# A change to a kernel

A Trainium2 kernel in raw Bass. Each change is traced through the code before it is run; then its result is given, and at the end why.

## The inputs

From the reference program:

~~~python
D_MODEL = 1024
BATCH = 1
SEQ = 256
DEPTH = 2
HEAD_DIM = 64
BLOCK = 128
A_HEADS = 8
A_KV_HEADS = 2
WINDOW = 128
B_HEADS = 8
FOX_BIAS_INIT = 3.0
C_HEADS = 8
IDX_HEADS = 4
IDX_DIM = 64
DSA_TOPK_MAX = 256
D_HEADS = 8
MLA_Q_RANK = 256
MLA_KV_RANK = 128
MLA_NOPE = 64
MLA_ROPE = 32
MLA_V = 64
ROPE_THETA = 10000.0
N_EXPERTS = 16
N_GROUPS = 4
EXPERTS_PER_GROUP = N_EXPERTS // N_GROUPS
TOPK_GROUPS = 1
TOPK_EXPERTS = 2
D_FF_EXPERT = 512
LN_EPS = 1e-5
RMS_EPS = 1e-6
ALPHA = (2 * DEPTH) ** 0.25
BETA = (8 * DEPTH) ** -0.25
N_EVEN = (DEPTH + 1) // 2
N_ODD = DEPTH // 2
MIX_WIDTH = A_HEADS * HEAD_DIM + B_HEADS * HEAD_DIM
EVEN_SIZES = (A_HEADS * HEAD_DIM, A_KV_HEADS * HEAD_DIM, A_KV_HEADS * HEAD_DIM,
              B_HEADS * HEAD_DIM, B_HEADS * HEAD_DIM, B_HEADS * HEAD_DIM, B_HEADS)
EVEN_VALUE_SLOTS = (2, 5)
ODD_VALUE_SLOTS = (2,)
N_SUB = 3
HALF_STEP = 0.5
D_FF = 2816
CONV_WIDTH = 4
EPS = 1e-6
LRU_WIDTH = D_MODEL
LRU_HEADS = 8
LRU_C = 8.0
def setup_inputs(seed=0):
    out = dict(first_inputs(seed))
    for name, value in second_inputs(seed + 1).items():
        if name != "x":
            out[name + "_2"] = value
    return out
def setup_inputs(seed=0):
    import zlib
    import numpy as np
    out = dict(_drawn_inputs(seed))
    spreads = {}
    factors = {'even_b_f': 40.008,
     'even_sinks': 2.713,
     'odd_q_norm': 8.0,
     'odd_kv_norm': 8.0,
     'lru_ba_2': 8.0,
     'lru_bx_2': 8.0,
     'ssd_conv_b_2': 3.327,
     'ssd_d_2': 3.231,
     'mlstm_conv_b_2': 2.97,
     'mlstm_norm_g_2': 2.886,
     'mlstm_skip_2': 4.309}
    for name, (base, spread) in spreads.items():
        noise = np.random.default_rng([zlib.crc32(name.encode()), seed]).standard_normal(out[name].shape)
        drawn = base * np.exp(spread * noise) if base else spread * noise
        out[name] = jnp.asarray(drawn.astype(out[name].dtype))
    for name, factor in factors.items():
        out[name] = (out[name] * factor).astype(out[name].dtype)
    return out
~~~

## The kernel

This version passes the check below. Parts that the changes do not touch are left out, as marked.

~~~python
from contextlib import ExitStack
import numpy as np
import concourse.bass as bass
from concourse import mybir
ALU = mybir.AluOpType
ACT = mybir.ActivationFunctionType
F32 = mybir.dt.float32
F32R = mybir.dt.float32r
AX = mybir.AxisListType
P = 128
T = 256
TT = T // P
# ... lines 13 to 15 left out
MW = P + T
# ... lines 17 to 54 left out
EVEN_IN, ODD_IN, HYB_IN = 2312, 1380, 4624
PW = 768
PC = 256
EVEN_SPANS = [(0, 256), (256, 1024), (1024, 1792), (1792, 2304)]
HYB_SPANS = [(1024, 1792), (1792, 2560), (4096, 4624), (2560, 3328), (3328, 4096), (0, 768), (768, 1024)]
C_ID, C_NEGW, C_NEGC, C_CAUS, C_TRIT, C_BD, C_COS, C_SIN, C_TIE, NCONST = np.cumsum(
# ... lines 61 to 63 left out
class Stage:
    def __init__(self, name, kind, n, u, cb, ub, v2, me):
# ... lines 66 to 69 left out
        self.pieces, self.used, self.n_proj, self.before = [], [], 0, None
# ... lines 71 to 90 left out
def constants():
# ... lines 92 to 106 left out
    c[:, C_COS:C_COS + 32] = np.cos(ang).reshape(TT, P, 16).transpose(1, 0, 2).reshape(P, 32)
    c[:, C_SIN:C_SIN + 32] = np.sin(ang).reshape(TT, P, 16).transpose(1, 0, 2).reshape(P, 32)
# ... lines 109 to 135 left out
def make_plan(a):
    items, plan = [], []
    def project(r, w, spans=None):
# ... lines 139 to 143 left out
        r.n_proj = len(r.pieces)
# ... lines 145 to 150 left out
    for name in STAGES:
# ... lines 152 to 183 left out
        for p in range(len(r.pieces)):
# ... lines 185 to 187 left out
            used += -(-r.pieces[p][3] // P) if name in ("hyb", "mlstm") and p < r.n_proj else 1
# ... lines 189 to 197 left out
    for r, after in zip(work, work[1:]):
        after.before = r
    for r, after in zip(plan, plan[1:]):
        r.scaled_by_pool = r.kind in ("even", "moe", "odd") and after.kind in ("even", "moe", "odd")
    return items, plan, v2
def program(nc, a, out):
    items, plan, v2_end = make_plan(a)
    with ExitStack() as ctx:
        sems = {}
        def S(name):
            if name not in sems:
                sems[name] = ctx.enter_context(nc.semaphore(name))
            return sems[name]
# ... lines 211 to 217 left out
        CON = sb("CON", [P, NCONST])
# ... lines 219 to 234 left out
        WGH, WGL = (sb(n, [P, 2, 2 * KD * P], F32R) for n in ("WGH", "WGL"))
        XTB = sb("XTB", [P, 2, KD, T], F32R)
        XTH, XTL = XTB[:, 0, :, :], XTB[:, 1, :, :]
        with nc.sbuf_tensor("AR", [P, NAR], F32) as AR:
# ... lines 239 to 249 left out
        ID = CON[:, C_ID:C_ID + P]
# ... lines 251 to 265 left out
            def c(self, ins):
                self.n += 1
                ins.then_inc(S(self.name), 1)
                self.e.wait_ge(S(self.name), self.n)
        def bc(ap, shape):
            return ap.to_broadcast(shape)
# ... lines 272 to 274 left out
        LG = carve(A0 + 1024, 2, MW)
        PB = carve(A0 + 1024 + 2 * MW, 2, MW)
# ... lines 277 to 287 left out
        TMO = carve(0, TT, ODD_IN)
        WUQ = carve(TT * ODD_IN, 2, 768)
        DQ = carve(A1, TT, 8, 96)
        DKV = carve(A1 + 1536, TT, 8, 128)
        DK = carve(A1 + 3584, TT, 8, 96)
        SELM = carve(A1 + 5120, MW)
        SCR = carve(A1 + 5120 + MW, MW)
        TMPS = carve(A1 + 5120 + 2 * MW, MW)
        CQT = carve(A1 + 6272, 3, T)
        WUKV = carve(A1 + 6272 + 768, 1024)
        KZO = CQT[:, 0:2, :]
        CQN = DKV[:, :, 0:3, :]
        QIT = DQ.rearrange("p t h d -> p (t h d)")[:, 0:5 * T].rearrange("p (h t) -> p h t", t=T)
# ... lines 301 to 308 left out
        IOTA, EID, RANK, SLOTC, IOTA2, SLOTC2, FOLD = (
            MC[:, c0 - C_IOTA:c0 - C_IOTA + n] for c0, n in
# ... lines 311 to 367 left out
        def units_of(name):
# ... lines 369 to 377 left out
            else:
# ... lines 379 to 381 left out
                for h in range(8):
                    out_.append(Head(kind="dsa", h=h, scale=HD ** -0.5, at=HD * h, q=QK[:, (h // 2) % 2, 0:T],
                                     k=KZO[:, h % 2, :], v=TMO[:, :, 576:640]))
# ... lines 385 to 403 left out
        TILE_OF = {r.name: [(p, j) for p in range(r.n_proj) for j in range(-(-r.pieces[p][3] // P))]
# ... lines 405 to 538 left out
        def _(pool):
# ... lines 540 to 577 left out
            gmul(G4, G4, bc(by_row.unsqueeze(3), (P, 48, 4, 8)), ALU.mult).then_inc(S("fold"), 1)
            gmul(K4, K4, bc(WQKV[:, 0, :, :].unsqueeze(2), (P, 16, 4, 4)), ALU.mult).then_inc(S("fold"), 1)
# ... lines 580 to 592 left out
            for n, r in enumerate(plan):
# ... lines 594 to 646 left out
                if r.name == "mlstm":
# ... lines 648 to 650 left out
                    for h in range(4):
# ... lines 652 to 655 left out
                        for dst, w in zip(BDS[h], (0, 2)):
                            for j in range(4):
                                ins = nc.gpsimd.tensor_tensor(
                                    dst[:, j, :].rearrange("p (n o) -> p n o", o=4),
                                    bc(WQKV[:, w, 4 * h + j, :].unsqueeze(1), (P, 32, 4)),
                                    CON[:, C_BD:C_BD + 128].rearrange("p (n o) -> p n o", o=4), ALU.mult)
# ... lines 662 to 669 left out
        def _(pe):
# ... lines 671 to 689 left out
            def out_rows(r, half=0):
                for q in range(4):
                    out_piece(r, r.n_proj + 4 * half + q, 2 * q, r.sb + KD // 2 * (1 + half))
            def out_piece(r, p, k0, split):
# ... lines 694 to 698 left out
                for k, t in sorted(by_k, key=lambda x: x[1]) if last else by_k:
                    if last and k == 0 and t == 1:
                        ins.then_inc(S("y0"), 1)
                    for q, (x_, w_) in enumerate(((XTH, hi), (XTH, lo), (XTL, hi))):
                        for h in range(2):
                            ins = mm(PSY[:, t, 512 * h:512 * h + 512], x_[:, k0 + k, t * P:(t + 1) * P],
                                     w_[:, k, 512 * h:512 * h + 512], start=p == r.n_proj and k == 0 and q == 0,
                                     stop=last and k == 1 and q == 2, skip_group_check=True)
                ins.then_inc(S("w_used"), 1)
            def project(r, evac):
                for p in range(r.n_proj):
                    w, i, c0 = r.pieces[p][3], p // 3, PC * (p % 3)
# ... lines 711 to 716 left out
                    if c0 == 0 and i >= 2:
# ... lines 718 to 720 left out
                    for t in range(TT):
                        for k in range(KD):
                            if p == 0 and t == 0 and k % 2 == 0:
                                pe.wait_ge(S("x_low"), r.sb + k // 2 + 1)
                            for q, (x_, w_) in enumerate(((XTH, hi), (XTH, lo), (XTL, hi))):
                                ins = mm(PS[:, 4 * (i % 2) + 2 * t + c0 // 512, c0 % 512:c0 % 512 + w],
# ... lines 727 to 744 left out
            def attention(r, units):
                groups = GROUPS[r.name]
                first = {i: g for g, (_, i) in enumerate(groups)}
                def transposed(g):
# ... lines 749 to 752 left out
                    for t in range(TT):
# ... lines 754 to 763 left out
                        elif kind == "mla":
                            nc.tensor.transpose(q_[0:96, :], DQ[:, t, i, :], ID)
                            ins = nc.tensor.transpose(k_[0:96, :], DK[:, t, i, :], ID)
                        else:
                            h = i - 8
                            ins = nc.tensor.transpose(q_, TMO[:, t, HD * h:HD * h + P], ID)
                            if i == 8:
                                ins = nc.tensor.transpose(k_[0:HD, :], TMO[:, t, 512:576], ID)
                    ins.then_inc(S("qk_ps"), 1)
                def scores(i):
# ... lines 774 to 777 left out
                    for t, (c0, c1) in enumerate(BLK):
                        ins = mm(PS[:, 2 + b, c0:c1], w.q[:, t * P:(t + 1) * P], w.k[:, 0:c1 - c0],
                                 start=True, stop=True)
                    ins.then_inc(S("scores"), 1)
                def probs(i):
# ... lines 783 to 786 left out
                    for c in range(3):
                        ins = nc.tensor.transpose(PS[:, 4 + b, c * P:(c + 1) * P], PB[:, b, c * P:(c + 1) * P], ID)
# ... lines 789 to 829 left out
            def odd(r):
# ... lines 831 to 834 left out
                for h in range(5):
                    for t in range(TT):
                        ins = nc.tensor.transpose(PS[0:HD, h // 2, (h % 2) * T + t * P:(h % 2) * T + (t + 1) * P],
                                                  TMO[:, t, 640 + HD * h:640 + HD * (h + 1)], ID)
                ins.then_inc(S("odd_ps"), 1)
                pe.wait_ge(S("qit"), 3)
                for h in range(4):
                    for t, (c0, c1) in enumerate(BLK):
                        ins = mm(PS[:, 4 + h, c0:c1], QIT[0:HD, h, t * P:(t + 1) * P], QIT[0:HD, 4, 0:c1 - c0],
                                 start=True, stop=True)
                    ins.then_inc(S("dots"), 1)
                pe.wait_ge(S("odd_made"), 1)
# ... lines 847 to 852 left out
                pe.wait_ge(S("odd_made"), 2)
                for t in range(TT):
                    for c0, c1 in ((0, 512), (512, 768)):
                        for k in range(2):
                            ins = mm(PS[:, 4 + 2 * t + c0 // 512, 0:c1 - c0], CQT[:, k, t * P:(t + 1) * P],
                                     WUQ[:, k, c0:c1], start=k == 0, stop=k == 1)
# ... lines 859 to 864 left out
                pe.wait_ge(S("odd_made"), 3)
# ... lines 866 to 940 left out
            def moe(r):
# ... lines 942 to 1062 left out
                def marks(i):
# ... lines 1064 to 1071 left out
                    if i >= DENSE:
                        col_ = [bc(MKR[:, j, i - 1:i], (P, P)) for j in range(TT)]
# ... lines 1074 to 1172 left out
            def hyb(r):
# ... lines 1174 to 1212 left out
                def spread(h):
# ... lines 1214 to 1216 left out
                    one = bc(ID[:, h:h + 1], (P, P))
                    tri = CON[:, C_CAUS:C_CAUS + P]
# ... lines 1219 to 1238 left out
                def lru_out(q):
                    out_piece(r, r.n_proj + q, 2 * q, r.sb + KD // 2)
# ... lines 1241 to 1255 left out
            def mlstm(r):
# ... lines 1257 to 1285 left out
                def scores(h):
# ... lines 1287 to 1303 left out
                    one, tri = bc(ID[0:4, h:h + 1], (4, P)), CON[:, C_CAUS:C_CAUS + P]
# ... lines 1305 to 1315 left out
                def values(h):
                    pe.wait_ge(S("pm"), h + 1)
                    pe.wait_ge(S("v2"), 2 * (h + 1))
                    for t in range(TT):
                        for s in range(t + 1):
                            c0 = s * T if t == s else P
                            ins = mm(PS[:, 4, MW + t:MW + t + 1], PM[:, c0:c0 + P], ONES[:, 0:1],
                                     start=s == 0, stop=s == t)
                    for t in range(TT):
                        for s in range(t + 1):
                            c0 = s * T if t == s else P
                            ins = mm(PS[:, 6 + t, :], PM[:, c0:c0 + P], VM[:, s, :], start=s == 0, stop=s == t)
# ... lines 1328 to 1344 left out
                for q in range(4):
                    out_piece(r, r.n_proj + q, 2 * q, r.sb + KD // 2)
# ... lines 1347 to 1377 left out
        def _(act):
# ... lines 1379 to 1423 left out
            def high(r, p):
                if p >= len(r.pieces):
                    return
                n = r.pieces[p][0]
                act.wait_ge(S(f"w_land{n % SLOTS}"), LANDS[n])
                if p >= 2:
                    act.wait_ge(S("w_used"), r.used[p - 2])
                elif r.before and r.before.kind == "moe":
                    act.wait_ge(S("m_used"), N_PIECE * (r.before.me + 1) - 2)
                elif r.cb:
                    act.wait_ge(S("gate_up"), r.cb - 1 + (p + len(r.pieces)) % 2)
                raw, hi, _ = piece(r, p)
                f(hi, raw, ACT.Copy).then_inc(S("piece_hi"), 1)
            def prepare(r):
# ... lines 1438 to 1440 left out
                elif r.items:
                    split_high(r, 0, True)
                else:
                    high(r, 0)
                    high(r, 1)
            def gate_row_out(r):
                act.wait_ge(S("row_ps"), r.v2 + 1)
                f(ROWB[:, 0, :], PS[:, 6:8, :].rearrange("p j n -> p (j n)"), ACT.Copy).then_inc(S("row"), 1)
            def attention(r, units):
                n = len(units)
                first = {i: g for g, (_, i) in enumerate(GROUPS[r.name])}
                def copies(g):
                    kind, i = GROUPS[r.name][g]
                    w, b = units[i], g % 2
                    act.wait_ge(S("qk_ps"), GROUP_BASE[r.name] + g + 1)
                    q_, k_ = PS[:, b, 0:T], PS[:, b, T:2 * T]
                    if kind == "window":
                        if i >= 4:
                            act.wait_ge(S("scores"), r.ub + i - 2)
                        f(w.q, q_, ACT.Copy, scale=w.scale).then_inc(S("qk"), 1)
                        if i % 4 == 0:
                            for m in range(2):
                                f(KZ[HD * m:HD * m + HD, i // 2 + m, :], k_[0:HD, :], ACT.Copy).then_inc(S("qk"), 1)
                    elif kind == "fox":
                        if i >= 12:
                            act.wait_ge(S("scores"), r.ub + i - 2)
                        for m in range(2):
                            rows = slice(HD * m, HD * m + HD)
                            f(units[i + m].q[0:HD, :], q_[rows, :], ACT.Copy, scale=w.scale).then_inc(S("qk"), 1)
                            f(units[i + m].k[0:HD, :], k_[rows, :], ACT.Copy).then_inc(S("qk"), 1)
                    elif kind == "mla":
                        if i >= 2:
                            act.wait_ge(S("scores"), r.ub + i - 1)
                        f(w.q[0:96, :], q_[0:96, :], ACT.Copy, scale=w.scale).then_inc(S("qk"), 1)
                        f(w.k[0:96, :], k_[0:96, :], ACT.Copy).then_inc(S("qk"), 1)
                    else:
                        act.wait_ge(S("scores"), r.ub + (7 if i == 8 else 8 if i == 10 else i - 2))
                        f(w.q, q_, ACT.Copy, scale=w.scale).then_inc(S("qk"), 1)
                        if i == 8:
                            for m in range(2):
                                f(KZO[HD * m:HD * m + HD, m, :], k_[0:HD, :], ACT.Copy).then_inc(S("qk"), 1)
                for i in range(n + 2):
                    if i in first:
                        copies(first[i])
                    if i >= 2:
                        u, b = r.ub + i - 2, i % 2
                        act.wait_ge(S("pt_ps"), u + 1)
                        if u >= 2:
                            act.wait_ge(S("o_ps"), u - 1)
                        f(PT[:, b, :], PS[:, 4 + b, 0:MW], ACT.Copy).then_inc(S("pt"), 1)
                    if 1 <= i <= n:
                        u, w, b = r.ub + i - 1, units[i - 1], (i - 1) % 2
                        act.wait_ge(S("nm"), u + 1)
                        if u >= 2:
                            act.wait_ge(S("pt_ps"), u - 1)
                        if w.kind == "window":
                            c(f(ES[:, b, :], NM[:, b, :], ACT.Exp, bias=SINK[:, w.h:w.h + 1]))
                        for t, (c0, c1) in enumerate(BLK):
                            f(PB[:, b, c0:c1], LG[:, b, c0:c1], ACT.Exp, bias=NM[:, b, t:t + 1],
                              accum_out=SM[:, b, t:t + 1]).then_inc(S("p"), 1)
            def even(r):
                trn_out(r, r.u)
                prepare(r)
                act.dma_start(CON[:, P:NCONST], a["const"][:, P:NCONST]).then_inc(S("con_load"), 16)
                for i in range(3):
                    for p in range(3 * i, 3 * i + 3 if i < 2 else 8):
                        high(r, p + 2)
                    act.wait_ge(S("w_used"), r.used[3 * i + 2])
                    f(TM[:, :, PW * i:PW * (i + 1)],
                      PS[:, 4 * (i % 2):4 * (i % 2) + 4, :].rearrange("p (t h) n -> p t (h n)", t=TT)[:, :, 0:PW],
                      ACT.Copy).then_inc(S("tm_even"), 1)
                    if i == 1:
                        softplus_exp(SPW[0:8, 2, :], SPW[0:8, 1, :])
                attention(r, units_of("even"))
                high(r, r.n_proj + 1)
                trn_out(r, r.u + 1)
                for p in range(r.n_proj, len(r.pieces)):
                    high(r, p + 2)
                prepare(AFTER[r.name])
                norm_roots(r)
# ... lines 1521 to 1527 stand in the diff
                      PS[:, 4 * i:4 * i + 4, :].rearrange("p (t h) n -> p t (h n)", t=TT)[:, :, 0:w],
                      ACT.Copy).then_inc(S("tm_odd"), 1)
                act.wait_ge(S("tm_odd"), 2)
                for m, (c0, c1) in enumerate(((964, 1220), (1220, 1348))):
                    for t in range(TT):
                        c(f(XN[:, 0, 0:c1 - c0], TMO[:, t, c0:c1], ACT.Square, scale=(c1 - c0) ** -0.5,
                            accum_out=SSQ4[:, 2 * m + t:2 * m + t + 1]))
                act.wait_ge(S("odd_ps"), 1)
                for b in range(3):
                    m = 2 if b < 2 else 1
# ... lines 1538 to 1543 stand in the diff
                    f(CQT[:, k, :], PS[:, k, 0:T], ACT.Copy, scale=g).then_inc(S("cqt"), 1)
                act.wait_ge(S("odd_ps"), 3)
                f(DQ.rearrange("p t h d -> p t (h d)"),
                  PS[:, 4:8, :].rearrange("p (t h) n -> p t (h n)", t=TT)[:, :, 0:768], ACT.Copy).then_inc(S("dqkv"), 1)
                act.wait_ge(S("odd_ps"), 4)
                f(DKV.rearrange("p t h d -> p t (h d)"),
                  PS[:, 0:4, :].rearrange("p (t h) n -> p t (h n)", t=TT), ACT.Copy).then_inc(S("dqkv"), 1)
                attention(r, units_of("odd"))
                trn_out(r, r.u + 1)
                for p in range(r.n_proj, len(r.pieces)):
                    high(r, p + 2)
                prepare(AFTER[r.name])
                norm_roots(r)
            def mod_load(r, m):
                if m >= TURN * (3 if r.kind == "moe" else 4):
                    return
                q = TURN * MOD_TURNS[r.name] + m
                turn, k = q // TURN, q % TURN
                if q >= 2:
                    act.wait_ge(S("mod_acc"), q - 1)
                src = a["ada_w_2"][turn // 9, k * P:(k + 1) * P, AW * (turn % 9):AW * (turn % 9 + 1)]
                act.dma_start(ADW[:, q % 2, :], src).then_inc(S(f"mod_land{q % 2}"), 16)
            def expert_high(r, p):
                base = N_PIECE * r.me
                if p >= N_PIECE:
                    return
                act.wait_ge(S(f"m_land{p % 6}"), 16 * (NE * r.me + p // 6 + 1))
                if p >= 4:
                    act.wait_ge(S("m_used"), base + p - 3)
                elif p >= 2:
                    act.wait_ge(S("w_used"), r.wb)
                elif r.before:
                    act.wait_ge(S("w_used"), r.before.used[p - 2])
                raw, hi, _ = expert_piece(r, p)
                f(hi, raw, ACT.Copy).then_inc(S("m_hi"), 1)
            def split_high(r, j, gate_up):
                s, b = (r.n + j // CH) % SLOTS, j % 2
                gu, dn = raw_slot(r, j)
                if gate_up:
                    act.wait_ge(S(f"f_land{s}"), GU_LANDS[r.n + j // CH])
                    if j >= 2:
                        act.wait_ge(S("gate_up"), r.cb + j - 1)
                    elif r.before and r.before.kind == "moe":
                        act.wait_ge(S("m_used"), N_PIECE * (r.before.me + 1) - 2)
                    elif r.before and r.before.items:
                        act.wait_ge(S("gate_up"), r.cb + j - 1)
                    elif r.before:
                        act.wait_ge(S("w_used"), r.before.used[j - 2])
                    f(WGH[:, b, :].rearrange("p (k f) -> p k f", f=P), gu, ACT.Copy).then_inc(S("hi_gu"), 1)
                else:
                    act.wait_ge(S(f"w_land{s}"), LANDS[r.n + j // CH])
                    if j >= 2:
                        act.wait_ge(S("w_used"), r.wb + j - 1)
                    f(WDH[:, b, :], dn, ACT.Copy).then_inc(S("hi_dn"), 1)
            def hidden_start(r):
                split_high(r, 1, True)
                if r.wb:
                    act.wait_ge(S("w_used"), r.wb)
                split_high(r, 0, False)
            def hidden_layer(r):
                modulated = r.name in MOD_TURNS
                after = AFTER[r.name] if r.name in AFTER else None
                for j in range(CH * r.items):
                    if after and early(after) and not exists(r, j, 1):
                        if after.items:
                            split_high(after, 0, True)
                        else:
                            high(after, 0)
                    act.wait_ge(S("gate_up"), r.cb + j + 1)
                    if j >= 2:
                        act.wait_ge(S("hidden"), r.cb + j - 1)
                    f(SG[:, j % 2, :], PS[:, 4 + j % 2, 0:T], ACT.Silu).then_inc(S("silu"), 1)
                    if modulated and j and j % 5 < 4:
                        mod_load(r, TURN * (j // 5) + 2 * (j % 5) + 1)
                    if exists(r, j, 2):
                        split_high(r, j + 2, True)
                    if exists(r, j, 1):
                        split_high(r, j + 1, False)
                    if modulated and (j + 1) % 5 < 4:
                        mod_load(r, TURN * ((j + 1) // 5) + 2 * ((j + 1) % 5))
                if after and not after.items:
                    if not early(after):
                        high(after, 0)
                    high(after, 1)
# ... lines 1628 to 1770 left out
            def hyb(r):
# ... lines 1772 to 1776 left out
                for f_, k in enumerate(HYB_TILES):
                    p = TILE_OF["hyb"][f_][0]
                    if f_ + 1 == len(HYB_TILES) or TILE_OF["hyb"][f_ + 1][0] != p:
                        high(r, p + 2)
# ... lines 1781 to 1819 left out
                for h in range(16):
# ... lines 1821 to 1823 left out
                    for t, (c0, c1) in enumerate(((0, T), (T, MW))):
                        f(EH[:, h % 2, c0:c1], PS[:, 4 + h % 2, c0:c1], ACT.Exp,
                          bias=ACD[:, 16 * t + h:16 * t + h + 1]).then_inc(S("eh"), 1)
                    if h in (7, 10):
                        high(r, r.n_proj + h // 3)
                    if h == 14:
                        high(r, r.n_proj + 4)
                act.wait_ge(S("sq_out"), 1)
                f(H2_RS[:, 0, :], H2_RS[:, 0, :], ACT.Sqrt).then_inc(S("sd"), 1)
                high(r, r.n_proj + 5)
                act.wait_ge(S("sq_out"), 2)
                f(H2_RS[:, 1, :], H2_RS[:, 1, :], ACT.Sqrt).then_inc(S("sd"), 1)
                for p in range(r.n_proj + 4, len(r.pieces)):
                    high(r, p + 2)
# ... lines 1838 to 1850 left out
            def mlstm(r):
# ... lines 1852 to 1854 left out
                for f_ in range(32):
                    if f_ % 2 == 1:
                        high(r, (f_ + 1) // 2 + 1)
# ... lines 1858 to 1870 left out
                for h in range(4):
# ... lines 1872 to 1887 left out
                    for t, (c0, c1) in enumerate(((0, T), (T, MW))):
                        f(EM[:, c0:c1], PS[:, 4, c0:c1], ACT.Exp, bias=GTOK[:, 0, t, h:h + 1]).then_inc(S("em_exp"), 1)
# ... lines 1890 to 1892 left out
                for p in range(r.n_proj, len(r.pieces)):
                    high(r, p + 2)
# ... lines 1895 to 1897 left out
            act.dma_start(CON[:, 0:P], a["const"][:, 0:P]).then_inc(S("con_load"), 16)
# ... lines 1899 to 1903 left out
        def _(dve):
# ... lines 1905 to 1908 left out
            def mark():
                marks[0] += 1
                return V.memset(MARKS[0:1, marks[0]:marks[0] + 1], 0.0)
# ... lines 1912 to 1921 left out
            def softplus(out_, x_, a_, e, d, w, beside=None):
# ... lines 1923 to 1925 left out
                mark().then_inc(S("sp_a"), 1)
# ... lines 1927 to 1941 left out
            def low(r, p):
                if p >= len(r.pieces):
                    return
                dve.wait_ge(S("piece_hi"), r.pb + p + 1)
                raw, hi, lo = piece(r, p)
                tt(lo, raw, hi.bitcast(F32), ALU.subtract).then_inc(S("piece_lo"), 1)
            def first_low(r, m):
# ... lines 1949 to 1952 left out
                else:
                    low(r, m)
# ... lines 1955 to 1964 left out
            def residual_norm(r):
# ... lines 1966 to 1977 left out
                for t in range(TT):
# ... lines 1979 to 1990 left out
                    mark().then_inc(S("var"), 1)
# ... lines 1992 to 1998 left out
                mark().then_inc(S("x_ready"), 1)
# ... lines 2000 to 2005 left out
            def diagonals(r):
                i = r.layer * 3 + r.sub
                c(tt(DG, bc(ID.unsqueeze(1), (P, KD, P)), bc(MODG[:, i, :].unsqueeze(2), (P, KD, P))))
                mark().then_inc(S("diag"), 1)
# ... lines 2010 to 2021 left out
            def attention(r, units, beside=None):
                n = len(units)
                for i in range(n + 2):
# ... lines 2025 to 2030 left out
                    if i < n:
# ... lines 2032 to 2035 left out
                        s, lg = PS[:, 2 + b, 0:MW], LG[:, b, :]
                        slope = 2.0 ** -(w.h + 1)
                        if w.kind == "window":
                            stt(lg, CON[:, C_NEGW:C_NEGW + MW], slope, s, ALU.mult, ALU.add).then_inc(S("logits"), 1)
                        elif w.kind == "dsa":
                            stt(lg, CON[:, C_NEGC:C_NEGC + MW], slope, s, ALU.mult, ALU.add).then_inc(S("logits"), 1)
                            dve.wait_ge(S("logits"), u + 1)
                            c(tt(lg, lg, SELM, ALU.add))
                        elif w.kind == "mla":
                            tt(lg, s, CON[:, C_CAUS:C_CAUS + MW], ALU.add).then_inc(S("logits"), 1)
                        else:
                            for t, (c0, c1) in enumerate(BLK):
                                ins = stt(lg[:, c0:c1], s[:, c0:c1], CTOK[:, t, w.h:w.h + 1],
                                          CON[:, C_CAUS + c0:C_CAUS + c1], ALU.add, ALU.add)
                                if t == 0:
                                    c(ins)
                            ins.then_inc(S("logits"), 1)
                        dve.wait_ge(S("logits"), u + 1)
                        for t, (c0, c1) in enumerate(BLK):
                            ins = V.tensor_reduce(NM[:, b, t:t + 1], lg[:, c0:c1], AX.X, ALU.max, negate=True)
                            if t == 0 or w.kind == "window":
                                c(ins)
                        if w.kind == "window":
                            ins = ts(NM[:, b, :], NM[:, b, :], NSINK[:, w.h:w.h + 1], None, ALU.min)
                        ins.then_inc(S("nm"), 1)
                    if beside:
                        beside(i)
                    if i >= 2:
                        u, w, b = r.ub + i - 2, units[i - 2], i % 2
                        dve.wait_ge(S("o_ps"), u + 1)
                        tt(XN[:, :, w.at:w.at + HD], PS[:, 6 + b, 0:2 * HD].rearrange("p (t d) -> p t d", t=TT),
                           bc(RC[:, b, :].unsqueeze(2), (P, TT, HD))).then_inc(S("o"), 1)
                dve.wait_ge(S("o"), r.ub + n)
            def columns():
                for t in range(ROW_TILES):
                    m = min(P, NROWS - t * P)
                    dve.wait_ge(S("cols_ps"), t + 1)
                    V.tensor_copy(COL[:, t * P:t * P + m], PS[:, 4 + t, 0:m]).then_inc(S("cols"), 1)
                dve.wait_ge(S("cols"), ROW_TILES)
                mark().then_inc(S("cols_done"), 1)
            def even(r):
                dve.wait_ge(S("x_load"), 32)
                for t in range(TT):
                    mark().then_inc(S(f"xn{t}"), 1)
                first_low(r, 0)
                split_x(r)
                first_low(r, 1)
                low(r, 2)
                V.memset(QF[HD:P, :, :], 0.0)
                low(r, 3)
                V.memset(KF[HD:P, :, :], 0.0)
                c(V.memset(KZ, 0.0))
                low(r, 4)
                V.tensor_copy(QF[HD:HD + 8, :, :], bc(ID[HD:HD + 8, HD:HD + 8].unsqueeze(2), (8, 8, T)))
                dve.wait_ge(S("small_load"), 16 * N_SMALL)
                c(ts(NSINK, SINK[:, :], -1.0))
                for p in range(5, 8):
                    low(r, p)
                dve.wait_ge(S("w_used"), r.forget_used)
                ts(SPW[0:8, 0, :], PS[0:8, 3, 0:T], -1.0, BF[0:8, 0:1], ALU.mult, ALU.subtract).then_inc(S("forget"), 1)
                dve.wait_ge(S("forget"), 1)
                def last_low(k):
                    if k == 1:
                        low(r, 8)
                softplus(SPW[0:8, 5, :], *[SPW[0:8, k, :] for k in range(5)], beside=last_low)
                c(V.tensor_tensor_scan(NCT[0:8, :], ONES[0:8, :], SPW[0:8, 5, :], 0.0, ALU.mult, ALU.add))
                ts(CT[0:8, :], NCT[0:8, :], -1.0).then_inc(S("ct"), 1)
                V.tensor_copy(KF[HD:HD + 8, :, :], bc(NCT[0:8, :].unsqueeze(1), (8, 4, T)))
                columns()
                low(r, 9)
                dve.wait_ge(S("ct_ps"), 1)
                V.tensor_copy(CTOK.rearrange("p t h -> p (t h)"), PS[:, 4, 0:16]).then_inc(S("ctok"), 1)
                dve.wait_ge(S("ctok"), 1)
                dve.wait_ge(S("con_load"), 32)
                dve.wait_ge(S("fold"), N_FOLD)
                attention(r, units_of("even"))
                for t in range(TT):
                    mark().then_inc(S(f"xn{t}"), 1)
                low(r, r.n_proj + 1)
                split_x(r, True)
                for p in range(r.n_proj, len(r.pieces)):
                    low(r, p + 2)
                residual_norm(r)
            def rope(dst1, dst2, x1, x2, cos, sin, s4):
                for s_, (x_, y_) in zip(s4, ((x1, cos), (x2, sin), (x1, sin), (x2, cos))):
                    c(tt(s_, x_, y_))
                c(tt(dst1, s4[0], s4[1], ALU.subtract))
                c(tt(dst2, s4[2], s4[3], ALU.add))
            def odd(r):
                first_low(r, 0)
# ... lines 2126 to 2132 stand in the diff
                    c(ts(CQN[:, t, 0:2, :].rearrange("p k d -> p (k d)"), TMO[:, t, 964:1220], RS4[:, t:t + 1]))
                    c(ts(CQN[:, t, 2, :], TMO[:, t, 1220:1348], RS4[:, 2 + t:3 + t]))
                mark().then_inc(S("odd_made"), 1)
                c(ts(WI, TMO[:, :, 960:964], 1.0 / 16))
                for h in range(4):
                    dve.wait_ge(S("dots"), h + 1)
                    for t, (c0, c1) in enumerate(BLK):
                        dst = SCR if h == 0 else TMPS
                        c(ts(dst[:, c0:c1], PS[:, 4 + h, c0:c1], 0.0, WI[:, t, h:h + 1], ALU.max, ALU.mult))
                    if h:
# ... lines 2143 to 2163 stand in the diff
                        for b, (c0, c1) in enumerate(BLK):
                            m8 = M8[:, 0:8] if b == 0 else M8B
                            c(V.max(m8, SCR[:, c0:c1]))
                            c(V.match_replace(SCR[:, c0:c1], m8, SCR[:, c0:c1], -3.0e38))
                    if i == 7:
                        c(ts(SELM, SCR, -2.0e38, None, ALU.is_le))
                        c(ts(SELM, SELM, 1.0, -NEG, ALU.subtract, ALU.mult))
                attention(r, units_of("odd"), select)
                for t in range(TT):
                    mark().then_inc(S(f"xn{t}"), 1)
                split_x(r, True)
                for p in range(r.n_proj, len(r.pieces)):
                    low(r, p + 2)
                residual_norm(r)
            def first_of(dst, x_, m, tie, n, tmp):
                c(V.tensor_reduce(m, x_, AX.X, ALU.max))
                c(tt(tmp, x_, bc(m.unsqueeze(2), (P, TT, n)), ALU.is_equal))
                c(tt(tmp, tmp, bc(tie.unsqueeze(1), (P, TT, n))))
                c(V.tensor_reduce(m, tmp, AX.X, ALU.max))
                c(tt(dst, tmp, bc(m.unsqueeze(2), (P, TT, n)), ALU.is_equal))
            def route(r):
                v = [RT[:, k, :].rearrange("p (t e) -> p t e", t=TT) for k in range(12)]
                aff, sel, one1, one2, tmp, w = v[0], v[1], v[2], v[3], v[4], v[5]
                grp, gone, gtmp = v[6][:, :, 0:4], v[7][:, :, 0:4], v[8][:, :, 0:4]
                m = RT[:, 9, 0:2]
                dve.wait_ge(S("m_prep"), 2 * r.me + 1)
                dve.wait_ge(S("later_load"), 16 * N_LATER)
                c(tt(sel, aff, bc(RB[:, :].unsqueeze(1), (P, TT, NE)), ALU.add))
                q = sel.rearrange("p t (g e) -> p t g e", g=4)
                for k, (i, j) in enumerate(((0, 1), (0, 2), (0, 3), (1, 2), (1, 3), (2, 3))):
                    c(tt(RP[:, :, :, k], q[:, :, :, i], q[:, :, :, j], ALU.add))
                c(V.tensor_reduce(grp, RP, AX.X, ALU.max))
                first_of(gone, grp, m, CON[:, C_TIE:C_TIE + 4], 4, gtmp)
                c(ts(gone, gone, 1.0, -NEG, ALU.subtract, ALU.mult))
                for t in range(TT):
                    c(tt(sel[:, t, :].rearrange("p (g e) -> p g e", g=4), sel[:, t, :].rearrange("p (g e) -> p g e", g=4),
                         bc(gone[:, t, :].unsqueeze(2), (P, 4, 4)), ALU.add))
                first_of(one1, sel, m, CON[:, C_TIE:C_TIE + NE], NE, tmp)
                c(stt(sel, one1, 10 * NEG, sel, ALU.mult, ALU.add))
                first_of(one2, sel, m, CON[:, C_TIE:C_TIE + NE], NE, tmp)
                c(tt(one1, one1, one2, ALU.add))
                mark().then_inc(S("m_route"), 1)
                c(tt(w, one1, aff))
                c(V.tensor_reduce(m, w, AX.X, ALU.add))
                c(V.reciprocal(m, m))
                c(tt(v[11], w, bc(m.unsqueeze(2), (P, TT, NE))))
            def rank(r):
                dve.wait_ge(S("con_load"), 32 + 32 * (r.me + 1))
                dve.wait_ge(S("m_route_ps"), 3 * r.me + 2)
                c(stt(KEY, PS[:, 1, 1:NE], 16.0, EID, ALU.mult, ALU.subtract))
                mark().then_inc(S("m_route"), 1)
                c(tt(CMP, bc(KEY.unsqueeze(1), (P, 15, 15)), bc(KEY.unsqueeze(2), (P, 15, 15)), ALU.is_gt))
                c(V.tensor_reduce(RK, CMP, AX.X, ALU.add))
                c(tt(OH, bc(RK.unsqueeze(1), (P, 15, 15)), bc(RANK.unsqueeze(2), (P, 15, 15)), ALU.is_equal))
                c(tt(CMP, OH, bc(EID.unsqueeze(1), (P, 15, 15))))
                c(V.tensor_reduce(IDF[:, 0:15], CMP, AX.X, ALU.add))
                V.tensor_copy(IDX[:, 0:15], IDF[:, 0:15]).then_inc(S("m_route"), 1)
            def reorder(r):
                c(V.memset(MRF, 0.0))
                for t in range(TT):
                    for k, dst in ((2, MRF), (11, GTR)):
                        v = RT[:, k, NE * t + 1:NE * t + NE]
                        c(tt(CMP, OH, bc(v.unsqueeze(1), (P, 15, 15))))
                        c(V.tensor_reduce(dst[:, t, 0:15], CMP, AX.X, ALU.add))
                V.tensor_copy(MKR[:, :, :], MRF).then_inc(S("m_route"), 1)
            def split_low(r, j, gate_up):
                b = j % 2
                gu, dn = raw_slot(r, j)
                if gate_up:
                    dve.wait_ge(S("hi_gu"), r.cb + j + 1)
                    high = WGH[:, b, :].bitcast(F32).rearrange("p (k f) -> p k f", f=P)
                    tt(WGL[:, b, :].rearrange("p (k f) -> p k f", f=P), gu, high, ALU.subtract).then_inc(S("lo_gu"), 1)
                else:
                    dve.wait_ge(S("hi_dn"), r.cb + j + 1)
                    tt(WDL[:, b, :], dn, WDH[:, b, :].bitcast(F32), ALU.subtract).then_inc(S("lo_dn"), 1)
            def mod_product(q):
                m = q % TURN
                dve.wait_ge(S(f"mod_land{q % 2}"), 16 * (q // 2 + 1))
                if m == 0:
                    if q:
                        dve.wait_ge(S("mod_ps"), q // TURN)
# ... lines 2245 to 2456 left out
            def hyb(r):
                begin(r)
                c(V.memset(RAW[:, :, 0:3], 0.0))
                mark().then_inc(S("hyb_made"), 1)
# ... lines 2461 to 2463 left out
                for f_, k in enumerate(HYB_TILES):
                    p = TILE_OF["hyb"][f_][0]
                    if f_ + 1 == len(HYB_TILES) or TILE_OF["hyb"][f_ + 1][0] != p:
                        low(r, p + 2)
# ... lines 2468 to 2473 left out
                    if f_ == 8:
# ... lines 2475 to 2478 left out
                        mark().then_inc(S("hyb_made"), 1)
                    if f_ == STEP_AT:
# ... lines 2481 to 2488 left out
                        mark().then_inc(S("hyb_made"), 1)
                    if f_ == LRU_AT + 10:
                        dve.wait_ge(S("a_squared"), 1)
                        c(stt(RG, H2, 1.0, RG, ALU.add, ALU.mult))
                        mark().then_inc(S("lru_one"), 1)
                        mark().then_inc(S("hyb_made"), 1)
# ... lines 2495 to 2512 left out
                for t in range(TT):
                    for j in range(2):
                        dve.wait_ge(S("xs_ps"), 2 * t + j + 1)
                        tt(XN[:, t, 512 * j:512 * j + 512].rearrange("p (h d) -> p h d", h=8),
                           PS[:, 4 + 2 * t + j, :].rearrange("p (h d) -> p h d", h=8),
                           bc(ACD[:, 32 + 16 * t + 8 * j:32 + 16 * t + 8 * j + 8].unsqueeze(2), (P, 8, 64)))\
                            .then_inc(S("xd"), 1)
                for g in range(2):
                    dve.wait_ge(S("cb_ps"), g + 1)
                    tt(CBM[:, g, :], PS[:, 2 + g, 0:MW], CON[:, C_TRIT:C_TRIT + MW]).then_inc(S("cbm"), 1)
# ... lines 2523 to 2536 left out
                for h in range(17):
# ... lines 2538 to 2542 left out
                    if h in (7, 10):
                        low(r, r.n_proj + h // 3)
# ... lines 2545 to 2550 left out
                    if h == 14:
                        low(r, r.n_proj + 4)
                ys(7)
                gated(1)
                def normed(g):
                    inverse(H2_RS[:, g, :], H2_RS[:, g, :], "hyb", g)
                    for k in range(4 * g, 4 * g + 4):
                        c(stt(ZH[:, k, :], ZH[:, k, :], col("ssd_norm_g_2", k), H2_RS[:, g, :], ALU.mult, ALU.mult))
                        if k % 2 == 1:
                            dve.wait_ge(S("w_used"), r.used[r.n_proj + k // 2])
# ... lines 2561 to 2563 left out
                low(r, r.n_proj + 5)
                normed(1)
                low(r, r.n_proj + 6)
                low(r, r.n_proj + 7)
                residual_gate(r)
            def mlstm(r):
# ... lines 2570 to 2574 left out
                for k in range(16):
                    if k % 2 == 0:
                        low(r, k // 2 + 2)
# ... lines 2578 to 2580 left out
                for p in range(10, 13):
                    low(r, p)
                def beside(k):
                    if k == 8:
                        low(r, 13)
                    if k == 4:
                        low(r, 14)
# ... lines 2588 to 2593 left out
                low(r, 15)
# ... lines 2595 to 2600 left out
                mark().then_inc(S("gtok_in"), 1)
                low(r, 16)
                low(r, 17)
# ... lines 2604 to 2610 left out
                def out_split(q):
                    low(r, r.n_proj + q + 2)
                    dve.wait_ge(S("w_used"), r.used[r.n_proj + q])
                    split_tiles(r.sb + KD + q, 2 * q, ZM[:, KD + 2 * q:KD + 2 * q + 2, :])
                probs(0)
                for h in range(4):
# ... lines 2617 to 2634 left out
                    mark().then_inc(S("hn"), 1)
# ... lines 2636 to 2648 left out
                    mark().then_inc(S("ym_read"), 1)
# ... lines 2650 to 2654 left out
                low(r, r.n_proj + 6)
                low(r, r.n_proj + 7)
# ... lines 2657 to 2674 left out
            else:
                for t in range(TT):
                    c(V.tensor_copy(XN[:, t, :], X[:, t, :]))
                    mark().then_inc(S("final"), 1)
# ... lines 2679 to 2690 left out
~~~

## The check

Each version is built for the chip and then run in the instruction-level simulator with its race detector on. The run must end, and the outputs must be finite and agree with the reference within bounds. A version can fail by a data race, a semaphore race, a deadlock, NaN or inf, wrong values, a read of memory that it has not written, or a refusal by the build. The simulator fills memory that was never written with NaN and refuses most reads of bytes that still belong to an earlier tile.

## Change 1, to the kernel above

~~~diff
--- before.py
+++ after.py
@@ -1521,7 +1521,7 @@
             def odd(r):
                 trn_out(r, r.u, norm=True)
                 for i, w in enumerate((PW, ODD_IN - PW)):
-                    for p in range(3 * i, 3 * i + 3):
+                    for p in range(3 * i, 3 * i + 3 - i):
                         high(r, p + 2)
                     act.wait_ge(S("w_used"), r.used[3 * i + 2])
                     f(TMO[:, :, PW * i:PW * i + w],
@@ -1538,6 +1538,7 @@
                     f(QIT[0:HD, 2 * b:2 * b + m, :],
                       PS[0:HD, b, 0:m * T].rearrange("p (m t) -> p m t", m=m), ACT.Copy).then_inc(S("qit"), 1)
                 f(SD4, SSQ4, ACT.Sqrt, bias=EPSC[:, 1:2]).then_inc(S("sd"), 1)
+                high(r, r.n_proj + 1)
                 act.wait_ge(S("odd_ps"), 2)
                 for k in range(3):
                     g = col("odd_q_norm", k) if k < 2 else col("odd_kv_norm")
@@ -2126,7 +2127,7 @@
                 split_x(r)
                 first_low(r, 1)
                 V.memset(QK[96:P, :, :], 0.0)
-                for p in range(r.n_proj):
+                for p in range(r.n_proj - 1):
                     low(r, p + 2)
                 inverse(RS4, SD4, "odd", "q")
                 for t in range(TT):
@@ -2143,21 +2144,21 @@
                         c(tt(SCR, SCR, TMPS, ALU.add))
                 c(tt(SCR, SCR, CON[:, C_CAUS:C_CAUS + MW], ALU.add))
                 mark().then_inc(S("odd_made"), 1)
+                cos, sin = (CON[:, c0:c0 + 32].rearrange("p (t d) -> p t d", t=TT) for c0 in (C_COS, C_SIN))
+                low(r, r.n_proj + 1)
+                KR = TMPS[:, 0:64].rearrange("p (t d) -> p t d", t=TT)
+                rope(KR[:, :, 0:16], KR[:, :, 16:32], TMO[:, :, 1348:1364], TMO[:, :, 1364:1380], cos, sin,
+                     [SELM[:, 32 * i:32 * i + 32].rearrange("p (t d) -> p t d", t=TT) for i in range(4)])
+                for t in range(TT):
+                    c(V.tensor_copy(DK[:, t, :, 64:96], bc(KR[:, t, :].unsqueeze(1), (P, 8, 32))))
+                c(V.memset(KZO, 0.0))
                 dve.wait_ge(S("dqkv"), 1)
-                s4 = [SELM[:, 128 * i:128 * i + 128] for i in range(3)] + [TMPS[:, 0:128]]
-                for t in range(TT):
-                    cos = CON[:, C_COS + 16 * t:C_COS + 16 * t + 16]
-                    sin = CON[:, C_SIN + 16 * t:C_SIN + 16 * t + 16]
-                    rope(DQ[:, t, :, 64:80], DQ[:, t, :, 80:96], DQ[:, t, :, 64:80], DQ[:, t, :, 80:96],
-                         bc(cos.unsqueeze(1), (P, 8, 16)), bc(sin.unsqueeze(1), (P, 8, 16)),
-                         [s_.rearrange("p (h d) -> p h d", h=8) for s_ in s4])
-                    rope(TMPS[:, 128:144], TMPS[:, 144:160], TMO[:, t, 1348:1364], TMO[:, t, 1364:1380], cos, sin,
-                         [s_[:, 0:16] for s_ in s4])
-                    c(V.tensor_copy(DK[:, t, :, 64:96], bc(TMPS[:, 128:160].unsqueeze(1), (P, 8, 32))))
+                rope(DQ[:, :, :, 64:80], DQ[:, :, :, 80:96], DQ[:, :, :, 64:80], DQ[:, :, :, 80:96],
+                     bc(cos.unsqueeze(2), (P, TT, 8, 16)), bc(sin.unsqueeze(2), (P, TT, 8, 16)),
+                     [B_[:, i, 0:256].rearrange("p (t h d) -> p t h d", t=TT, h=8) for B_ in (LG, PB) for i in range(2)])
                 dve.wait_ge(S("dqkv"), 2)
                 c(V.tensor_copy(DK[:, 0, :, 0:64], DKV[:, 0, :, 0:64]))
                 c(V.tensor_copy(DK[:, 1, :, 0:64], DKV[:, 1, :, 0:64]))
-                c(V.memset(KZO, 0.0))
                 mark().then_inc(S("odd_made"), 1)
                 def select(i):
                     if i < 8:
~~~

### Trace

**Step 1. The hunks in order.**
- Hunk 1 (ACT `odd`): the inner loop over `p` becomes `range(3 * i, 3 * i + 3 - i)`. It touches `piece_hi`, `w_land`, `w_used` and the `WGH` slots.
- Hunk 2 (ACT `odd`): adds `high(r, r.n_proj + 1)` after the `SD4` square root and before `act.wait_ge(S("odd_ps"), 2)`.
- Hunk 3 (DVE `odd`): `low` runs for `range(r.n_proj - 1)`.
- Hunk 4 (DVE `odd`): after the second `odd_made` mark, adds `low(r, r.n_proj + 1)`. The key rope is done for both row tiles with scratch in `TMPS` and `SELM`. The `DK` rope columns and `V.memset(KZO, 0.0)` move in front of `dve.wait_ge(S("dqkv"), 1)`. The query rope becomes four-dimensional, with scratch in `LG` and `PB`.

**Step 2. Piece counts on ACT.** The width 1380 in pieces of `PC` = 256 gives five full pieces and one of 100, so `n_proj` = 6.
- Trip i = 0: p = 0, 1, 2, calling `high` for 2, 3, 4.
- Trip i = 1: `range(3, 5)`, p = 3, 4, calling `high` for 5 and 6.
- The moved call is `high(r, 7)`. The tail loop from p = 6 calls 8, 9 and onward.

Every piece is still split once and in ascending order, so the `piece_hi` counts keep their meaning.

**Step 3. Piece counts on DVE.** `range(5)` gives `low` for 2 to 6, then `low(r, 7)` comes later, and the tail starts at 8. `low(7)` waits `S("piece_hi")` at `r.pb + 8`, which is met by exactly the moved `high(7)`. The order is unchanged.

**Step 4. Can the moved pair deadlock?** `high(7)` waits for its weight landing and for `w_used` at `r.used[5]`. ACT has already waited `r.used[3 * i + 2]` with i = 1, which is `r.used[5]`. On ACT the call follows the three `qit` copies, so PE can produce `dots` without it. DVE reaches `low(7)` after `dots` 4 and the second mark, and `high(7)` waits on nothing that DVE produces after that point. Piece 7 is first consumed by the output product after attention. The loader's lines are left out, so its slot release is not seen. On the printed lines no cycle forms.

**Step 5. Is the `WGL` slot free for `low(7)`?** Piece 5 appears to be the former holder of that half, going by `high`'s own wait on `r.used[p - 2]`. `high(7)` waits for `used[5]`, and `low(7)` waits for `high(7)`. Closed by `dve.wait_ge(S("piece_hi"), r.pb + p + 1)`.

**Step 6. The key rope.** `KR` is `TMPS[:, 0:64]` seen as [128, 2, 32]. The last reader of `TMPS` is `c(tt(SCR, SCR, TMPS, ALU.add))`, a waited DVE instruction. The scratch is `SELM[:, 0:128]` in four pieces of 32, each [128, 2, 16]. `SELM` gets its real value only at `if i == 7`, so the scratch is dead by then.

The cosine table is filled by `reshape(TT, P, 16).transpose(1, 0, 2).reshape(P, 32)`, so columns 0–15 are tile 0 and 16–31 tile 1. The `"p (t d) -> p t d"` view matches. `TMO[:, :, 1348:1364]` is [128, 2, 16]. All shapes agree.

**Step 7. `DK` before `dqkv`.** `DK` occupies A1+3584 to A1+5120. `DKV` ends at A1+3584 and `SELM` starts at A1+5120, so neither touches it. ACT's two `dqkv` copies write `DQ` and `DKV` only. PE reads `DK` in the `mla` transposes, behind the third `odd_made` mark. Nothing printed in this phase conflicts.

**Step 8. The moved memset: who else holds the bytes of `KZO`?** The definition is `KZO = CQT[:, 0:2, :]`, so the memset clears `CQT[:, 0, :]` and `CQT[:, 1, :]`. These are the transposed, normalised query latents.

Their writer is ACT: `f(CQT[:, k, :], PS[:, k, 0:T], ACT.Copy, scale=g).then_inc(S("cqt"), 1)` for k = 0, 1, 2, after `act.wait_ge(S("odd_ps"), 2)`. Their reader is PE: `mm(PS[:, 4 + 2 * t + c0 // 512, 0:c1 - c0], CQT[:, k, t * P:(t + 1) * P], WUQ[:, k, c0:c1], ...)`, with t = 0, 1, two column ranges and k = 0, 1, eight products in program order. PE starts them only behind `pe.wait_ge(S("odd_made"), 2)`.

**Step 9. Does DVE wait for either before the memset?** Its foreign waits from `inverse(RS4, SD4, "odd", "q")` up to that line are:
- `sd`, inside or before the inverse: ACT's increment precedes the `CQT` copies.
- `dots` 1 to 4: PE's increments precede the transposes into `CQT`'s PSUM source.
- `piece_hi` for piece 7: ACT issues `high(7)` ahead of `act.wait_ge(S("odd_ps"), 2)`, so also before the copies.

The rope and the `DK` copies add only DVE's own `c` waits. The first wait that covers the eight products is `dve.wait_ge(S("dqkv"), 1)`: ACT raises it after `odd_ps` 3, which follows those products. That line now stands after the memset. In the removed code the memset stood after `dqkv` 2.

**Step 10. Does an order run the other way?** PE's products wait for `odd_made` 2, whose mark DVE issues before `low(7)` and the memset. That releases PE and puts none of the products ahead of the memset. The third mark follows the memset and gates the later PE work, not these products. So DVE's write of `CQT[:, 0:2, :]` and PE's reads are unordered, and ACT's writes of k = 0 and 1 are unordered with it too. The architecture page of the Trainium skill says the engines run in parallel and synchronise only through semaphores; program text order across them means nothing. If the memset lands mid-product, the query projection takes zeros. If ACT wrote late, `KZO` would keep stale values.

**Step 11. The query rope.** `DQ[:, :, :, 64:80]` is [128, 2, 8, 16], and `bc(cos.unsqueeze(2), ...)` has the same shape with a zero step over heads. That is three free dimensions, which fits the three 3-D patterns the Trainium skill's page on DVE scalar operands names for the two-tensor form. The scratch `B_[:, i, 0:256]` splits into 2·8·16 = 256, giving four pieces from `LG` and `PB`. `DQ` is read into all four before either half is overwritten. ACT's next write to `PB` waits `nm`, which DVE raises later. The values of A0 and A1 are left out, so overlap of `LG` and `PB` with other live regions cannot be added up, but both must coexist with `DQ` and `DKV` in attention anyway.

**Step 12. Weighing.** The piece moves, the key rope and the query rope close. The memset of `KZO` ahead of `dqkv` overwrites bytes that ACT writes and PE reads with no semaphore path in either direction. The missing order holds on every schedule, so the race detector should meet it whatever the timing; wrong values would come only as a consequence. The forecast is a data race on `CQT[:, 0:2, :]`.

Verdict before the run: it fails with a data race (chance of passing: 3 in 100).

### Result

The version failed with a data race.

~~~text
RaceCondition: Single-core race (core 0)
WRITE(AR) without proper synchronization with prior op READ(AR) which is PE instruction #2758, but this WRITE is only synchronized with PE instructions through #2745.
Prior Instruction I-4764 :  PE Matmult out=[dt.float32@PS_set+3584:[[4096, 128], [1, 256]]] in=[dt.float32@AR_set+3272:[[16192, 128], [1, 256]], dt.float32@AR_set+14336:[[16192, 128], [1, 128]]] start_tensor_calc=True stop_tensor_calc=False tile_size=(128, 128) tile_position=(0, 0) 
Current Instruction I-20087 : DVE Memset wait:S[dve_step]>=167 out=[dt.float32@AR_set+14208:[[16192, 128], [1, 512]]] mode=Const constant=0  update:S[dve_step]++1
~~~

## Trying a fix

Steps 8 to 10 found this: I-20087 is the moved `KZO` memset (14208, 512 words), and PE #2758 reads `CQT` at 14336, while DVE has covered PE only through #2745. The memset must follow `dqkv` 1; the other moved lines can stay.

~~~diff
--- before.py
+++ after.py
@@ -2152,6 +2152,6 @@
                 for t in range(TT):
                     c(V.tensor_copy(DK[:, t, :, 64:96], bc(KR[:, t, :].unsqueeze(1), (P, 8, 32))))
+                dve.wait_ge(S("dqkv"), 1)
                 c(V.memset(KZO, 0.0))
-                dve.wait_ge(S("dqkv"), 1)
                 rope(DQ[:, :, :, 64:80], DQ[:, :, :, 80:96], DQ[:, :, :, 64:80], DQ[:, :, :, 80:96],
                      bc(cos.unsqueeze(2), (P, TT, 8, 16)), bc(sin.unsqueeze(2), (P, TT, 8, 16)),
~~~

ACT raises `dqkv` 1 after its `CQT` copies and after `odd_ps` 3, which likely sits on the last query product. Both the writes and the reads of `CQT[:, 0:2, :]` then precede the memset. The memset still precedes the third `odd_made` mark and the copies into `KZO`. No count or space changes. What remains is a fault hidden behind the first, most plausibly in the `LG` and `PB` scratch, whose other users are partly left out. Chance of passing: 90 in 100.

The patched version passed the check.

The run confirms that the memset behind `dqkv` 1 is ordered and that the version passes the check; the patched version was not run on a chip. The patch cures the fault. It gives up only the clearing of `KZO` ahead of that wait. That `odd_ps` 3 is raised after the query products rests on left-out lines, as the forecast's "likely" admits. No run tested the other hunks alone.

## Why change 1 failed

The deciding rule is that engines order only through semaphores, from the Trainium skill's architecture page, which calls unsynchronised access to the same memory a real hazard. Before the change, the memset stood behind both `dqkv` waits. ACT raises `dqkv` after the `CQT` copies in its own program and after waiting for `odd_ps` 3. A chip could multiply zeroed latents, so the harm is real, though not run.

The trace in hindsight. The forecast was right, and steps 8 to 10 decided it. Step 9 rested on a left-out line for where `odd_ps` 3 is raised, and step 2 on left-out piece lines. Step 4's loader and step 11's placement of `LG` and `PB` also rested on lines not shown. The patched version keeps the moved piece calls and both new ropes, so for this check those doubts are settled. The unordered ACT writes of `CQT` in step 10 are not named by the message; the repaired position orders them too.

To carry over. When a memset or other initialisation is hoisted above a wait, resolve its buffer to the underlying view and list every other engine's earlier reads and writes of the aliases; then check that a wait left above it covers each one.
